# A change to a kernel

A Trainium2 kernel in raw Bass. Each change is traced through the code before it is run; then its result is given, and at the end why.

## The inputs

From the reference program:

~~~python
D_MODEL = 1024
BATCH = 1
SEQ = 512
DEPTH = 1
N_MIXERS = 2
N_HYENA_LAYERS = (DEPTH + N_MIXERS - 1) // N_MIXERS
N_NA_LAYERS = DEPTH // N_MIXERS
GRID_W = 64
RMS_EPS = 1e-6
HY_SHORT_CONV = 3
HY_EMB_DIM = 33
HY_N_BANDS = (HY_EMB_DIM - 1) // 2
HY_FILTER_WIDTH = 64
HY_FAST_DECAY_PCT = 0.3
HY_SLOW_DECAY_PCT = 1.5
HY_DECAY_TARGET = 1e-2
NA_HEADS = 16
NA_HEAD_DIM = D_MODEL // NA_HEADS
NA_KH = 8
NA_KW = 16
FFN_HIDDEN = -(-8 * D_MODEL // (3 * 256)) * 256
DEPTH_2 = 2
CHUNK = 64
N_MEM = 256
A_GROUPS = 4
A_GROUP_DIM = 128
A_WIDTH = A_GROUPS * A_GROUP_DIM
A_BLOCK = 128
FOX_HEADS = 8
FOX_HEAD_DIM = 64
FOX_WIDTH = FOX_HEADS * FOX_HEAD_DIM
Q_BLOCK = 128
POOL_WINDOWS = (2, 4, 8, 16)
POOL_GROUP_DIM = 128
POOL_WIDTH = len(POOL_WINDOWS) * POOL_GROUP_DIM
CONV_WIDTH = 512
CONV_K = 3
MIX_WIDTH = 1024
EVEN_IN = 2 * A_WIDTH + 3 * FOX_WIDTH + FOX_HEADS
ODD_IN = POOL_WIDTH + 3 * CONV_WIDTH
XA_HEADS = 4
XA_HEAD_DIM = 128
XA_WIDTH = XA_HEADS * XA_HEAD_DIM
def setup_inputs(seed=0):
    out = dict(first_inputs(seed))
    for name, value in second_inputs(seed + 1).items():
        if name != "x":
            out[name + "_2"] = value
    return out
def setup_inputs(seed=0):
    import zlib
    import numpy as np
    out = dict(_drawn_inputs(seed))
    spreads = {}
    factors = {'norm_ffn': 2.74,
     'hy_f_b1': 8.0,
     'hy_f_b2': 8.0,
     'hy_f_b3': 8.0,
     'hy_f_freq': 8.0,
     'g_xa_2': 8.0,
     'g_mem_2': 5.503,
     'xa_gq_2': 8.0,
     'xa_gk_2': 8.0,
     'e_g_qn_2': 6.017,
     'e_g_kn_2': 5.236,
     'o_s_pool_2': 2.932}
    for name, (base, spread) in spreads.items():
        noise = np.random.default_rng([zlib.crc32(name.encode()), seed]).standard_normal(out[name].shape)
        drawn = base * np.exp(spread * noise) if base else spread * noise
        out[name] = __import__('jax').numpy.asarray(drawn.astype(out[name].dtype))
    for name, factor in factors.items():
        out[name] = (out[name] * factor).astype(out[name].dtype)
    return out
~~~

## The kernel

This version passes the check below. Parts that the changes do not touch are left out, as marked.

~~~python
import math
from contextlib import ExitStack, contextmanager
import numpy as np
import concourse.bass as bass
from concourse import mybir
P = 128
T = 512
D = 1024
KT = D // P
TT = T // P
FF = -(-(8 * D) // (3 * 256)) * 256
FT = FF // P
# ... lines 13 to 25 left out
HALF = D // 2
# ... lines 27 to 101 left out
    def __init__(self, sem, step=1):
        self.sem, self.step, self.n, self.i, self.per = sem, step, 0, None, 0
# ... lines 104 to 106 left out
    def next(self, k=1):
        self.n += k
        return self.value()
@contextmanager
def counted_loop(eng, trips, counts):
# ... lines 112 to 116 left out
    for c, per in counts.items():
        assert c.n - start[c] == per, (c.sem, c.n - start[c], per)
        c.i, c.n = None, c.n + per * (trips - 1)
def build(nc, ins, out):
# ... lines 121 to 139 left out
    small = at("small", [P, 136])
# ... lines 141 to 187 left out
    s_hi = put("s_hi", [P, TT, HALF], F32R)
    s_lo = put("s_lo", [P, TT, HALF], F32R)
# ... lines 190 to 194 left out
    odd_part = late_h("odd_part", [P, 2, HALF])
    prod = late_h("prod", [P, 2, HALF])
    g_pm = at("g_pm", [P, 2, 2, 2, HALF], offset=tmp_at)
# ... lines 198 to 210 left out
    s_hi = [s_hi, at("s_hi1", [P, TT, HALF], F32R, offset=x_at)]
    s_lo = [s_lo, at("s_lo1", [P, TT, HALF], F32R, offset=x_at + 4 * TT * HALF)]
    x_again = at("x_again", [P, TT, D], offset=zpad_at)
    y_hi, y_lo, y_raw = [], [], []
    e_hi, e_lo, o_hi, o_lo = [[first, at(f"{name}1", [P, TT, HALF], F32R, offset=a_at + 4 * TT * HALF * i)]
                              for i, (name, first) in enumerate((("e_hi", e_hi), ("e_lo", e_lo), ("o_hi", o_hi), ("o_lo", o_lo)))]
    for half, start in enumerate((eo_at, a_at)):
# ... lines 218 to 243 left out
    assert pos[0] <= region + MIXED_AT
# ... lines 245 to 262 left out
    def turned(pt, p, qt, j=None):
        t, qs = pt[qt // 2][p % len(pt[qt // 2])], slice(qt % 2 * P, (qt % 2 + 1) * P)
# ... lines 265 to 280 left out
    assert pos[0] <= region + MIXED_AT
# ... lines 282 to 302 left out
    aux = ctx.enter_context(nc.psum_tensor("aux", [P, 4, 512], F32))
    def sem(name):
        return ctx.enter_context(nc.semaphore(name))
# ... lines 306 to 311 left out
    acc_free = sem("acc_free")
    aux_ready = sem("aux_ready")
    aux_free = sem("aux_free")
    act_input = sem("act_input")
    act_result = sem("act_result")
    act_step = sem("act_step")
    sine_ready = sem("sine_ready")
    z_ready, eo_formed, g_summed = sem("z_ready"), sem("eo_formed"), sem("g_summed")
    c_hi_ready, c_lo_ready = sem("c_hi_ready"), sem("c_lo_ready")
    late_eo_ready = sem("late_eo_ready")
    tap_sum = sem("tap_sum")
# ... lines 323 to 329 stand in the diff
    dve_step = sem("dve_step")
    out_done = sem("out_done")
    in_x = [sem(f"in_x{j}") for j in range(4)]
    in_ident, in_const, in_filter = sem("in_ident"), sem("in_const"), sem("in_filter")
    in_gain, in_param = sem("in_gain"), sem("in_param")
    in_half = [sem(f"in_half{h}") for h in range(2)]
# ... lines 336 to 342 left out
    assert DOWN[-1][1] == FT
# ... lines 344 to 347 left out
    mark, acc_mark = {}, {}
# ... lines 349 to 366 left out
    def half_inputs(eng, half):
        ch = slice(half * HALF, (half + 1) * HALF)
# ... lines 369 to 375 left out
    def _(pe):
        lo_seen, acc_freed, aux_freed = Count(w_lo_ready), Count(acc_free), Count(aux_free)
        inputs, squares, scaled = Count(pe_input), Count(sq_ready), Count(probs_scaled)
        n_acc, n_aux, scores = [0], [0], [0]
# ... lines 380 to 383 left out
        def open_acc(name=None):
            acc_mark[name] = n_acc[0]
            if n_acc[0] >= 4:
                pe.wait_ge(acc_free, acc_freed.next())
            n_acc[0] += 1
            return acc[:, (n_acc[0] - 1) % 4, :]
        def open_aux(name=None):
            if n_aux[0] >= 4:
                pe.wait_ge(aux_free, aux_freed.next())
            mark[name] = n_aux[0]
            n_aux[0] += 1
            return aux[:, (n_aux[0] - 1) % 4, :]
        def aux_result(name):
            pe.wait_ge(aux_free, mark[name] + 1)
# ... lines 398 to 409 left out
        def acc_result(name):
            pe.wait_ge(acc_free, acc_mark[name] + 1)
        def wide_block(r_hi, r_lo, kt=KT, outs=2, between=None, wait_from=KT, n=T, rows=P, name=None,
                       inside=None, each=None, low_from=KT):
# ... lines 414 to 434 left out
        def token_blocks(l_hi, l_lo, tiles, name=None, between=None, inside=None):
            banks = []
            for b in range(2):
                wh, wl = block_in(4, 512)
                for t in range(tiles):
# ... lines 440 to 443 left out
                    for k in range(4):
                        if t == 0 and k == 2:
                            second_half()
                        ts = slice(t * P, (t + 1) * P)
# ... lines 448 to 456 left out
        def stats(sums=sumsq, wait=True):
            if wait:
                pe.wait_ge(acc_free, n_acc[0] - 2)
            bank = open_aux("stats")
            nc.tensor.matmul(bank, ones[:, :], sums[:, :], start=True, stop=True).then_inc(aux_ready, 1)
        def stats_columns(*sums):
# ... lines 463 to 467 left out
            last.then_inc(aux_ready, 1)
        def transposes(name, parts, in_acc=False):
            bank = open_acc(name) if in_acc else open_aux(name)
            for j, part in enumerate(parts):
                n = part.shape[0]
                last = nc.tensor.transpose(bank[:, j * P:j * P + n], part, ident[0:n, 0:n])
            last.then_inc(acc_ready if in_acc else aux_ready, 1)
        def plain(name, l, r, rows=P, n=T):
            bank = open_aux(name)
            nc.tensor.matmul(bank[0:rows, 0:n], l, r, start=True, stop=True).then_inc(aux_ready, 1)
# ... lines 478 to 506 left out
        def taps(half, n):
# ... lines 508 to 511 left out
            for r in range(2):
# ... lines 513 to 516 left out
                nc.tensor.matmul(bank, h3[:, n * P:(n + 1) * P], f_wout[:, r, :], start=True, stop=True)\
                    .then_inc(aux_ready, 3 if last_taps and r else 1)
# ... lines 519 to 530 left out
        def signal(half, in_acc):
            for t in range(TT):
                par, j = t // 2, t % 2
                transposes(("s", half, t), [s_t[:, 4 * half + ct, 256 * j:256 * (j + 1)]
                                            .rearrange("c (n two) -> c two n", two=2)[:, par, :] for ct in range(4)],
                           in_acc=in_acc)
        def tap_norms():
            pe.wait_ge(tap_sum, 2 * TT)
# ... lines 539 to 544 stand in the diff
                                            start=True, stop=True)
            last.then_inc(aux_ready, 4)
        def forward(what, half, f, in_acc, middle=None):
            for par in range(2):
                if par and middle:
                    middle()
                for trig in range(2):
                    name = (what, half, f, 2 * par + trig)
                    if what == "G":
                        r_hi, r_lo = [tile[half] for tile in ((e_hi, e_lo), (o_hi, o_lo))[trig]]
                    else:
                        r_hi, r_lo = s_hi[half], s_lo[half]
                    bank = open_acc(name) if in_acc else open_aux(name)
                    cs = slice(256 * trig + P * f, 256 * trig + P * (f + 1))
                    for n in (2 * par, 2 * par + 1):
                        last = exact(bank, fwd_hi[:, n, cs], fwd_lo[:, n, cs], r_hi[:, n, :], r_lo[:, n, :],
                                     n == 2 * par, n == 2 * par + 1)
                    last.then_inc(acc_ready if in_acc else aux_ready, 1)
# ... lines 563 to 569 stand in the diff
                        ns = slice(256 * odd, 256 * (odd + 1))
                        for t in (j, 2 + j):
                            last = exact(banks[ct][:, ns], y_hi[half][:, 4 * odd + t, cs], y_lo[half][:, 4 * odd + t, cs],
                                         inv_hi[:, t, ns], inv_lo[:, t, ns], t == 0 and not odd, t == 3 and odd == 1)
                    if j == 1:
                        last.then_inc(acc_ready if in_acc else aux_ready, 1)
        pe.wait_ge(acc_free, 12)
        signal(0, False)
        fwd_hi, fwd_lo = block_in(TT, 512, whole=True)
        pe.wait_ge(eo_ready, 2 * TT)
        forward("G", 0, 0, True)
        tap_norms()
        aux_result(("s", 0, TT - 1))
        pe.wait_ge(acc_free, 24)
        forward("S", 0, 0, False, middle=lambda: signal(1, True))
        forward("G", 0, 1, True)
        forward("S", 0, 1, True)
        pe.wait_ge(eo_ready, 3 * TT)
        pe.wait_ge(late_eo_ready, TT)
        forward("G", 1, 0, False)
        acc_result(("s", 1, TT - 1))
        forward("S", 1, 0, False)
        forward("G", 1, 1, True)
# ... lines 593 to 603 left out
        def out_transposes(k, first):
            pe.wait_ge(acc_free, first + k + 1)
            transposes(("out", k), [x[:, k, t * P:(t + 1) * P] for t in range(TT)])
        def swiglu(last=False):
            wide_block(a_hi, a_lo, inside=stats, wait_from=0)
# ... lines 609 to 615 left out
            for pair in range(4):
                banks = []
                for k0, k1 in DOWN:
                    wh, wl = block_in(k1 - k0, 256)
                    for o in range(2):
                        if k0 == 0:
                            banks.append(open_acc())
                        cs = slice(o * P, (o + 1) * P)
# ... lines 624 to 644 left out
        def even_sums():
            pe.wait_ge(acc_free, n_acc[0] - 2)
            stats_columns(sumsq, tmp[4])
        def even_roots():
            operand()
            for first in (40, 44):
# ... lines 651 to 654 left out
                last.then_inc(aux_ready, 1)
        def gmlp(g):
# ... lines 657 to 660 left out
            last.then_inc(aux_ready, 1)
# ... lines 662 to 666 left out
        wide_block(a_hi, a_lo, inside=even_sums, wait_from=0)
# ... lines 668 to 670 left out
        token_blocks(a_hi, a_lo, TT, name="g")
# ... lines 672 to 678 left out
        token_blocks(a_hi, a_lo, TT, name="q", inside=gmlps)
# ... lines 680 to 683 left out
        token_blocks(a_hi, a_lo, TT, name="k", between=lambda: head_transposes("q", q_raw))
        token_blocks(a_hi, a_lo, TT, name="v", between=lambda: head_transposes("k", k_raw))
# ... lines 686 to 688 left out
        def mixed_values(p):
# ... lines 690 to 703 left out
            last.then_inc(aux_ready, 1)
# ... lines 705 to 733 left out
        banks = [open_acc(("mixed", o)) for o in range(2)]
# ... lines 735 to 752 left out
        def cross(layer):
# ... lines 754 to 757 left out
            def query_columns(first):
# ... lines 759 to 768 left out
                last.then_inc(aux_ready, 1 if first == 0 else 3)
# ... lines 770 to 784 left out
            def mix(h):
# ... lines 786 to 793 left out
                last.then_inc(aux_ready, 1)
# ... lines 795 to 852 left out
        wide_block(a_hi, a_lo, inside=stats, wait_from=0)
# ... lines 854 to 869 left out
    def _(dve):
        V = nc.vector
        acc_done, acc_read = Count(acc_ready), Count(acc_free)
        aux_done, aux_read = Count(aux_ready), Count(aux_free)
        to_act, from_act, to_pe, steps = Count(act_input), Count(act_result), Count(pe_input), Count(dve_step)
        n_acc, n_aux = [0], [0]
        inverted = Count(sums_inverted)
        taps_summed = Count(tap_sum)
        newest = [steps]
        def settle():
            if newest[0].n:
                dve.wait_ge(newest[0].sem, newest[0].value())
# ... lines 882 to 885 left out
        def step(ins):
            signal_with(ins, steps)
            settle()
        def for_act(ins):
            signal_with(ins, to_act)
        def for_pe(ins):
            signal_with(ins, to_pe)
        def acted(k=1):
            dve.wait_ge(act_result, from_act.next(k))
# ... lines 895 to 899 left out
        def free_acc(ins, again=False):
# ... lines 901 to 903 left out
        def take_aux():
            settle()
            dve.wait_ge(aux_ready, aux_done.next())
            n_aux[0] += 1
            return aux[:, (n_aux[0] - 1) % 4, :]
        def free_aux(ins, again=False):
# ... lines 910 to 955 left out
        def normed_sum(add, next_gain, after_second=None):
            late = []
            for k in range(KT):
                bank = take_acc()
                for_act(add(k, bank))
                settle()
# ... lines 962 to 971 left out
        for k in range(KT):
            bank, gain = take_aux(), par("norm_mix", k)
            acted()
            for_pe(V.scalar_tensor_tensor(a_lo[:, k, :], bank, gain, a_hi[:, k, :].bitcast(F32), ALU.mult, ALU.subtract))
            add_square(k, sumsq, tmp[k % 2], last=free_aux)
        free_aux(V.tensor_copy(param[:, :], take_aux()[:, 0:NCOL]), again=True)
        def layer_argument(j):
# ... lines 979 to 983 left out
            for part in TWO_PI:
                step(V.scalar_tensor_tensor(h, kbuf[:, :], -part, h, ALU.mult, ALU.add))
# ... lines 986 to 1001 left out
        def convolved(part, ct, e, bank):
            z, row = zbuf[e], part * KT + ct
            acted()
            step(V.scalar_tensor_tensor(bank, z[:, 1:T + 1], par("hy_conv_w", 24 + row), bank, ALU.mult, ALU.add))
            dst = (x0[:, ct, :], s_t[:, ct, :], bank)[part]
            ins = V.scalar_tensor_tensor(dst, z[:, 2:T + 2], par("hy_conv_w", 48 + row), bank, ALU.mult, ALU.add)
            if part == 2:
# ... lines 1009 to 1011 left out
        def taps(half, n):
            acted()
# ... lines 1014 to 1018 left out
            if half:
                dve.wait_ge(eo_ready, 2 * (n + 1))
            spare = 2 if (half, n) == (1, TT - 1) else 0
            aux_done.next(spare)
            aux_read.next(2 + spare)
            n_aux[0] += spare
            V.tensor_tensor(eo[:, 0, n, :], tap0[:, :], banks[1], ALU.add)
            signal_with(V.tensor_tensor(eo[:, 1, n, :], tap0[:, :], banks[1], ALU.subtract), pairs_formed)
        stats()
        for b in range(12):
            j, part = b // 3, b % 3
            bank = normed_z(part * KT + 2 * j, 0)
# ... lines 1031 to 1034 left out
            convolved(part, 2 * j, 0, bank)
            bank = normed_z(part * KT + 2 * j + 1, 1)
            convolved(part, 2 * j + 1, 1, bank)
        def take_four(in_acc):
            settle()
            done, count = (acc_done, n_acc) if in_acc else (aux_done, n_aux)
            dve.wait_ge(done.sem, done.next(4))
            assert count[0] % 4 == 0
            count[0] += 4
            return acc if in_acc else aux
        def free_four(ins, in_acc):
            freed = acc_read if in_acc else aux_read
# ... lines 1047 to 1057 stand in the diff
            V.tensor_tensor(g_pm[:, f, 1, :, :], banks[:, 0:2, :], odd_part[:, :, :], ALU.subtract)
            free_four(V.tensor_tensor(g_pm[:, f, 0, :, :], banks[:, 0:2, :], odd_part[:, :, :], ALU.add), in_acc)
        def both(bank):
            return bank.to_broadcast([P, 2, HALF])
        def signal_sums(in_acc, last=for_act):
            banks = take_four(in_acc)
            acted()
            step(V.tensor_tensor(banks[:, 2:4, :], banks[:, 0:2, :], odd_part[:, :, :], ALU.subtract))
            last(V.tensor_tensor(banks[:, 0:2, :], banks[:, 0:2, :], odd_part[:, :, :], ALU.add))
            settle()
        def sums_elsewhere(in_acc):
            done, freed, count = (acc_done, acc_read, n_acc) if in_acc else (aux_done, aux_read, n_aux)
# ... lines 1070 to 1096 stand in the diff
            k = 4 * half + ct
            bank = (take_acc() if in_acc else take_aux()).rearrange("p (two n) -> p two n", two=2)
            step(V.scalar_tensor_tensor(bank, bank, small[:, 32 + k:33 + k], by_parity(s_t[:, k, :]), ALU.mult, ALU.add))
            (free_acc if in_acc else free_aux)(V.tensor_tensor(by_parity(s_t[:, k, :]), bank, by_parity(x0[:, k, :]), ALU.mult))
        def gated_low(half, ct):
            k = 4 * half + ct
# ... lines 1103 to 1111 stand in the diff
                V.tensor_tensor(lo[1][:, n, :], eo[:, j, n, :], hi[1][:, n, :].bitcast(F32), ALU.subtract)\
                    .then_inc(late_eo_ready, 1)
        signal(1, True)
        signal_sums(False)
        sums_elsewhere(True)
        products(0, 0, False)
        signal_sums(True)
        products(0, 1, True)
        sums_elsewhere(False)
        signal_sums(False)
        products(1, 0, False)
# ... lines 1123 to 1128 stand in the diff
        gated(0, 0, False)
        for ct in range(1, 4):
            gated(0, ct, False)
            gated_low(0, ct - 1)
        gated_low(0, 3)
        for ct in range(4):
# ... lines 1135 to 1137 left out
        def hidden_pair(first):
            for j in range(2):
                free_acc(V.tensor_tensor(tmp[j][:, :], take_acc(), rstd[:, :], ALU.mult))
            for j in range(2):
                acted()
                free_acc(V.tensor_tensor(tmp[2 + j][:, :], take_acc(), rstd[:, :], ALU.mult), again=True)
                for_act(V.tensor_tensor(tmp[2 + j][:, :], tmp[2 + j][:, :], tmp[j][:, :], ALU.mult))
            for j in range(2):
                acted()
                halve(h_hi[:, first + j, :], h_lo[:, first + j, :], tmp[2 + j][:, :])
        def swiglu(finish):
            stats()
            hidden_pair(0)
            with counted_loop(dve, FT // 2 - 1, {acc_done: 4, acc_read: 4, to_act: 2, from_act: 4, to_pe: 2}) as i:
                hidden_pair(2 * i + 2)
            finish()
        def final_residual():
            gains = slice(COL["norm_final"], COL["norm_final"] + KT), slice(COL["g_mix_2"], COL["g_mix_2"] + KT)
            step(V.tensor_tensor(small[:, 80:80 + KT], param[:, gains[0]], param[:, gains[1]], ALU.mult))
            late = []
            for k in range(KT):
                bank = take_acc()
                for_act(V.tensor_tensor(x[:, k, :], x[:, k, :], bank, ALU.add))
                settle()
# ... lines 1162 to 1167 left out
            acted()
# ... lines 1169 to 1176 left out
        for j, ins in enumerate(newton(small[:, 40:48], small[:, 60:68], small[:, 68:76])):
            (for_pe if j == 2 else step)(ins)
            settle()
# ... lines 1180 to 1190 left out
        for t in range(TT):
            acted()
            step(V.tensor_reduce(row_small[:, 4 * t:4 * t + 4], tmp[t][:, :].rearrange("p (g c) -> p g c", g=4),
                                 axis=AX.X, op=ALU.add))
        root(row_small[:, 16:32], row_small[:, 0:16], P, (row_small[:, 32:48], row_small[:, 48:64]), psum=False, last=for_act)
        acc_read.next(TT)
        n_acc[0] += TT
        acc_done.next(TT)
        dve.wait_ge(acc_free, acc_read.value())
# ... lines 1200 to 1202 left out
        ins = V.tensor_tensor(gate[:, :], f_bank[0:8, :], rstd[0:8, :], ALU.mult)
        ins.then_inc(acc_free, 2)
        acc_read.next(2)
        newest[0] = acc_read
        settle()
        for_act(V.tensor_scalar(gate[:, :], gate[:, :], small[0:8, 0:1], None, ALU.add))
        step(V.memset(decay_r[:, :].bitcast(F32), 0.0))
        def decays():
            acted()
            f1 = tmp[4][0:8, :]
            step(V.scalar_tensor_tensor(gate[:, :], gate[:, :], 0.0, gate_log[:, :], ALU.min, ALU.subtract))
            step(V.tensor_tensor_scan(f1, ones[0:8, 0:1].to_broadcast([8, T]), gate[:, :], 0.0, ALU.mult, ALU.add))
            step(V.tensor_scalar(decay_r[0:8, :], f1, -1.0, None, ALU.mult))
            for r in (32, 96):
                step(V.scalar_tensor_tensor(decay_r[r:r + 8, :], f1, -1.0, decay_r[0:8, :].bitcast(F32), ALU.mult, ALU.subtract))
# ... lines 1218 to 1229 left out
        def normalized_heads(raw, first, end):
# ... lines 1231 to 1243 left out
            dve.wait_ge(acc_free, acc_read.next(end - first))
# ... lines 1245 to 1278 left out
        def next_aux():
            dve.wait_ge(aux_ready, aux_done.next())
# ... lines 1281 to 1283 left out
        for what, p, qt in FOX_DVE + [("O", PAIRS - 1, 0)]:
# ... lines 1285 to 1292 left out
            elif what == "R":
                dve.wait_ge(acc_free, exp_done[p, qt])
# ... lines 1295 to 1320 left out
        def cross(layer):
# ... lines 1322 to 1379 left out
            def inverse(h):
                dve.wait_ge(acc_free, exp_done[h])
# ... lines 1382 to 1391 left out
            def value_low(m):
# ... lines 1393 to 1397 left out
                else:
                    ins.then_inc(aux_free, 3)
# ... lines 1400 to 1496 left out
    def _(act):
        S = nc.scalar
        evac, results, steps, inputs = Count(acc_free), Count(act_result), Count(act_step), Count(act_input)
        outs_done, passed = Count(acc_ready), Count(w_passed)
        raw = [Count(r, 16) for r in raw_ready]
        n_split = [0]
        def split_next():
            b = n_split[0]
            if b >= len(block_outs):
                return
            act.wait_ge(raw_ready[b % 2], raw[b % 2].next())
            if b >= 2:
                outs = block_outs[b - 2]
                if outs:
                    act.wait_ge(acc_ready, outs_done.next(outs))
                else:
                    act.wait_ge(w_passed, passed.next())
            for half in BLK_HALVES:
                S.activation(w_hi[b % 2][:, half], w_raw[b % 2][:, half], ACT.Copy).then_inc(w_hi_ready, 1)
            n_split[0] += 1
        def result(ins):
            ins.then_inc(act_result, 1)
        def step(ins):
            ins.then_inc(act_step, 1)
            act.wait_ge(act_step, steps.next())
        def given(k=1):
            act.wait_ge(act_input, inputs.next(k))
        def evacuated(k=1):
            act.wait_ge(acc_free, evac.next(k))
        def new_x(k, gain, also=None):
# ... lines 1527 to 1529 left out
            result(S.activation(a_hi[:, k, :], x[:, k, :], ACT.Copy, scale=gain))
            if also:
                also(k)
            result(S.activation(bank, x[:, k, :], ACT.Square))
        def residual(gain, blocks=4, per=2, after_second=None):
            for b in range(blocks):
                for k in range(per * b, per * (b + 1)):
                    new_x(k, par(*gain(k)))
                    if k == per * (b + 1) - 1:
                        split_next()
# ... lines 1540 to 1543 left out
        def sine(j):
            act.wait_ge(aux_free, mark[("layer", j)] + 1)
            S.activation(h3[:, :] if j == 2 else hbuf[:, :], hbuf[:, :], ACT.Sin).then_inc(sine_ready, 1)
        for k in range(KT):
            if k == 2:
                split_next()
            n = mark[("x", k)]
            act.wait_ge(aux_ready, n + 1)
            if k >= 2:
                act.wait_ge(aux_free, n - 1)
            S.activation(tmp[k % 2][:, :], aux[:, n % 4, :], ACT.Square)
            if k == 0:
                act.wait_ge(aux_free, n)
            result(S.activation(a_hi[:, k, :], aux[:, n % 4, :], ACT.Copy, scale=par("norm_mix", k)))
        split_next()
        sine(0)
        def windows(half, n):
# ... lines 1561 to 1565 left out
            result(ins_)
        def even_odd_hi(half, n):
            S.activation(e_hi[half][:, n, :], eo[:, 0, n, :], ACT.Copy)
            S.activation(o_hi[half][:, n, :], eo[:, 1, n, :], ACT.Copy).then_inc(eo_hi_ready, 1)
        def tap_halves(half, n):
            last = mark[("taps", half, n, 1)]
# ... lines 1572 to 1575 left out
            S.activation(tap_abs[1][:, :], aux[:, last % 4, :], ACT.Abs)                .then_inc(aux_free, 4 if (half, n) == (1, TT - 1) else 2)
# ... lines 1577 to 1580 left out
        for b in range(12):
            j, part = b // 3, b % 3
            for e in range(2):
                if e:
                    if b == 0:
                        split_next()
                    if b in (1, 2):
                        sine(b)
                    if b - 1 in TAPS_AFTER:
                        tap_halves(*TAPS_AFTER[b - 1])
                row = part * KT + 2 * j + e
                act.wait_ge(z_ready, 2 * b + e + 1)
# ... lines 1593 to 1599 stand in the diff
        def banks_of(name):
            if name in acc_mark:
                act.wait_ge(acc_ready, acc_mark[name] + 1)
                return acc
            act.wait_ge(aux_ready, mark[name] + 1)
            return aux
        def freed(name):
            if name in acc_mark:
                act.wait_ge(acc_free, acc_mark[name] + 1)
# ... lines 1609 to 1619 stand in the diff
                S.activation(s_t[:, k, :], s_t[:, k, :], ACT.Copy, scale=par("hy_skip", k))
        def odd_copy(what, half, f):
            banks = banks_of((what, half, f, 3))
# ... lines 1623 to 1631 stand in the diff
                if odd:
                    freed(("S", half, f, 3))
                ts = slice(4 * odd + f, 4 * odd + 4, 2)
                S.activation(y_hi[half][:, ts, :], y_raw[half][:, ts, :], ACT.Copy).then_inc(y_hi_ready, 1)
        def gated_high(half, ct):
            freed(("y", half, ct))
            k = 4 * half + ct
            ins_ = S.activation(c_hi[:, k, :], s_t[:, k, :], ACT.Copy)
            result(ins_) if half == 0 else ins_.then_inc(c_hi_ready, 1)
        signal(0)
# ... lines 1642 to 1653 stand in the diff
        act.wait_ge(g_summed, 1)
        odd_copy("S", 0, 1)
        act.dma_start(x_again[:, :, :], ins["x"][0].rearrange("(t p) d -> p t d", p=P)).then_inc(in_x_again, 16)
        filter_copy(1, 0, False)
        act.wait_ge(g_summed, 2)
        odd_copy("S", 1, 0)
        spectrum_high(0, 1)
        filter_copy(1, 1, True)
        act.wait_ge(g_summed, 3)
        odd_copy("S", 1, 1)
        for k in range(KT):
            n = mark[("x again", k)]
            act.wait_ge(aux_ready, n + 1)
            S.activation(x[:, k, :], aux[:, n % 4, :], ACT.Copy).then_inc(aux_free, 1)
        spectrum_high(1, 0)
        split_next()
        spectrum_high(1, 1)
        for half in range(2):
            for ct in range(4):
                if (half, ct) == (1, 3):
                    split_next()
# ... lines 1675 to 1677 left out
        def hidden_pair(first):
            for j in range(2):
                if j:
                    split_next()
                evacuated()
                result(S.activation(tmp[j][:, :], tmp[j][:, :], ACT.Silu))
            for j in range(2):
                if j:
                    split_next()
                evac.next()
                given()
                result(S.activation(h_hi[:, first + j, :], tmp[2 + j][:, :], ACT.Copy))
        def swiglu(each):
            hidden_pair(0)
            before = n_split[0]
            with counted_loop(act, FT // 2 - 1, {raw[0]: 1, raw[1]: 1, outs_done: 4, evac: 4, inputs: 2}) as i:
                hidden_pair(2 * i + 2)
            n_split[0] = before + 2 * (FT // 2 - 1)
            for pair in range(4):
                split_next()
                split_next()
                for k in (2 * pair, 2 * pair + 1):
                    each(k)
                split_next()
# ... lines 1702 to 1710 left out
        split_next()
        for i in range(4):
            if i == 3:
                split_next()
            evacuated()
            S.activation(u_t[:, i, :], tmp[i][:, :], ACT.Gelu_apprx_tanh)
        S.activation(ident_r[:, :], ident, ACT.Copy)
        for i, scale in ((0, 0.0), (1, 1.0), (2, 0.0)):
            S.activation(masks[:, i * P:(i + 1) * P], c("mask", P) if scale else ident, ACT.Copy, scale=scale)
        act.wait_ge(in_even, 16 * 4)
        S.activation(sel_r[:, :], sel_raw[:, :], ACT.Copy)
        split_next()
        for t in range(TT):
            if t == TT - 1:
                split_next()
            n = acc_mark[("g", t)]
            act.wait_ge(acc_ready, n + 1)
            S.activation(g_tok[:, t, :], acc[:, n % 4, :], ACT.Gelu_apprx_tanh, scale=small[:, 40 + t:41 + t]).then_inc(acc_free, 1)
            act.wait_ge(acc_free, n + 1)
            result(S.activation(tmp[t][:, :], g_tok[:, t, :], ACT.Square))
        evac.next(TT)
        given()
        for t in range(TT):
            for g in range(4):
                v = g_tok[:, t, g * P:(g + 1) * P]
                ins_ = S.activation(v, v, ACT.Copy, scale=row_small[:, 16 + 4 * t + g:17 + 4 * t + g])
            ins_.then_inc(g_scaled, 1)
        split_next()
# ... lines 1739 to 1742 left out
        result(S.activation(gate_log[:, :], gate_log[:, :], ACT.Ln, bias=1.0))
        def spatial_high(g):
            act.wait_ge(aux_free, mark[("gmlp", g)] + 1)
            result(S.activation(ye_hi[:, g, :], u_t[:, g, :], ACT.Copy))
        def raw_squares(name, raw, first, end):
            for t in range(first, end):
                n = acc_mark[(name, t)]
                act.wait_ge(acc_ready, n + 1)
                result(S.activation(tmp[t][:, :], acc[:, n % 4, :], ACT.Square))
                act.wait_ge(acc_free, n)
                S.activation(raw[:, t, :], acc[:, n % 4, :], ACT.Copy).then_inc(acc_free, 1)
        def heads_high(name, hi, gain):
            for i in range(PAIRS):
                n = mark[(name, i)]
                act.wait_ge(aux_ready, n + 1)
# ... lines 1758 to 1782 left out
        for what, p, qt in FOX_PE + [("O", PAIRS - 1, 0)]:
            n = P * (qt + 1)
            if what == "S":
                given()
                for j in range(2):
# ... lines 1788 to 1790 left out
                    S.activation(prob_e[j][qt][:, :], bank, ACT.Exp, bias=small[:, 8 + i:9 + i],
                                 accum_out=small[:, 16 + i:17 + i]).then_inc(acc_free, 1)
            elif what == "T":
                for j in range(1 if qt < 2 else 2):
                    m = mark[("T", p, qt, j)]
                    act.wait_ge(aux_ready, m + 1)
                    result(S.activation(turned(pt_hi, p, qt, j), from_bank(aux[:, m % 4, :], qt), ACT.Copy))
            else:
                m = mark[("O", p)]
                act.wait_ge(aux_ready, m + 1)
# ... lines 1801 to 1803 left out
        def memory(layer):
# ... lines 1805 to 1809 left out
            for j in range(4):
                n = mark[("mem", layer, j)]
                act.wait_ge(aux_ready, n + 1)
# ... lines 1813 to 1819 left out
        def cross(layer):
# ... lines 1821 to 1824 left out
            def aux_bank(name):
                n = mark[name]
                act.wait_ge(aux_ready, n + 1)
# ... lines 1828 to 1832 left out
            def exponentials(h, parts=(0, 1)):
                for j in parts:
# ... lines 1835 to 1848 left out
                    ins_.then_inc(acc_free, 1)
# ... lines 1850 to 1858 left out
            split_next()
            query(0)
            query(1)
            split_next()
            for m in range(2):
                bank = aux_bank(("key", layer, m))
                result(S.activation(xk_hi[:, :, m * P:(m + 1) * P], bank.rearrange("p (h c) -> p h c", h=XH), ACT.Copy,
# ... lines 1866 to 1869 left out
            split_next()
            exponentials(1)
            split_next()
# ... lines 1873 to 1875 left out
            for m in range(2):
                act.wait_ge(values_ready, 2 * layer + m + 1)
                result(S.activation(xv_hi[:, m, :], aux[:, mark[("value", layer, m)] % 4, :], ACT.Copy,
# ... lines 1879 to 1885 left out
            split_next()
# ... lines 1887 to 1893 left out
        split_next()
        split_next()
        evac.next(4)
        for j in range(2):
            split_next()
            split_next()
            evac.next(4)
            if j == 0:
                for g in range(4):
                    n = mark[("pool", g)]
                    act.wait_ge(aux_ready, n + 1)
                    result(S.activation(yo_hi[:, g, :], aux[:, n % 4, :], ACT.Copy, scale=par("o_s_pool_2", g)))
            for e in range(2):
                if e and j == 0:
                    split_next()
                evacuated()
                result(S.activation(yo_hi[:, 4 + 2 * j + e, :], tmp[2 + e][:, :], ACT.Copy))
            if j:
                split_next()
# ... lines 1913 to 1917 left out
    def _(pool):
# ... lines 1919 to 1921 left out
        def lo_half(s):
            for half in BLK_HALVES:
                pool.wait_ge(w_hi_ready, hi_seen.next())
                nc.gpsimd.tensor_tensor(w_lo[s][:, half], w_raw[s][:, half], w_hi[s][:, half].bitcast(F32), ALU.subtract)\
                    .then_inc(w_lo_ready, 1)
        def add_taps(half, n):
            pool.wait_ge(aux_free, mark[("taps", half, n, 1)] + 1)
# ... lines 1929 to 1935 left out
        def even_odd_lo(half, n):
            pool.wait_ge(eo_hi_ready, eo_seen.next())
            for hi, lo, j in ((e_hi, e_lo, 0), (o_hi, o_lo, 1)):
                nc.gpsimd.tensor_tensor(lo[half][:, n, :], eo[:, j, n, :], hi[half][:, n, :].bitcast(F32), ALU.subtract)\
                    .then_inc(eo_ready, 1)
        steps, eo_seen = Count(pool_step), Count(eo_hi_ready)
        lo_half(0)
        lo_half(1)
        for b in range(12):
            if b - 1 in TAPS_AFTER:
                half, n = TAPS_AFTER[b - 1]
# ... lines 1947 to 1955 stand in the diff
                                        ALU.subtract).then_inc(y_lo_ready, 1)
        def filter_sums(half, f, freed, marks):
            pool.wait_ge(freed, marks[("G", half, f, 3)] + 1)
            nc.gpsimd.tensor_tensor(g_pm[:, f, 1, :, :], g_pm[:, f, 0, :, :], odd_part[:, :, :], ALU.subtract)
            nc.gpsimd.tensor_tensor(g_pm[:, f, 0, :, :], g_pm[:, f, 0, :, :], odd_part[:, :, :], ALU.add)\
                .then_inc(g_summed, 1)
# ... lines 1962 to 1967 stand in the diff
        spectrum_low(0, 1)
        filter_sums(1, 1, acc_free, acc_mark)
        spectrum_low(1, 0)
        lo_half(0)
        spectrum_low(1, 1)
        for ct in range(4):
            k = 4 + ct
            pool.wait_ge(c_hi_ready, ct + 1)
            nc.gpsimd.tensor_tensor(c_lo[:, k, :], s_t[:, k, :], c_hi[:, k, :].bitcast(F32), ALU.subtract).then_inc(c_lo_ready, 1)
        lo_half(1)
        def lo_blocks(first, end):
            if first % 2:
                lo_half(1)
                first += 1
            if end - first > 1:
                with counted_loop(pool, (end - first) // 2, {hi_seen: 4}):
                    for s in range(2):
                        lo_half(s)
            if end > first and end % 2:
                lo_half(0)
# ... lines 1988 to 2013 left out
    def _(sp):
# ... lines 2015 to 2089 left out
        for k in range(KT):
            sp.wait_ge(aux_free, mark[("out", k)] + 1)
# ... lines 2092 to 2101 left out
    arrays, ins = {}, {}
# ... lines 2103 to 2105 left out
        ins[name] = nc.dram_tensor(f"in_{name}", a.shape, _mybir.dt.from_np(a.dtype), kind="ExternalInput").ap()
# ... lines 2107 to 2110 left out
~~~

## The check

Each version is built for the chip and then run in the instruction-level simulator with its race detector on. The run must end, and the outputs must be finite and agree with the reference within bounds. A version can fail by a data race, a semaphore race, a deadlock, NaN or inf, wrong values, a read of memory that it has not written, or a refusal by the build. The simulator fills memory that was never written with NaN and refuses most reads of bytes that still belong to an earlier tile.

## Change 1, to the kernel above

~~~diff
--- before.py
+++ after.py
@@ -323,7 +323,7 @@
     eo_hi_ready = sem("eo_hi_ready")
     eo_ready = sem("eo_ready")
     y_hi_ready = sem("y_hi_ready")
-    y_lo_ready = sem("y_lo_ready")
+    y_lo_ready, y_lo_late = sem("y_lo_ready"), sem("y_lo_late")
     pool_step = sem("pool_step")
     sq_ready = sem("sq_ready")
     pe_input = sem("pe_input")
@@ -539,6 +539,7 @@
             for j in range(3):
                 open_aux(("no norm", j))
             bank = open_aux("norms")
+            assert mark["norms"] % 4 == 3
             for h, sums in enumerate((sumsq, sq)):
                 for ct in range(4):
                     last = nc.tensor.matmul(bank[:, 4 * h + ct:4 * h + ct + 1], sums[:, ct * P:(ct + 1) * P], ones[:, 0:1],
@@ -563,7 +564,10 @@
         def inverse(half, in_acc):
             banks = [open_acc(("y", half, ct)) if in_acc else open_aux(("y", half, ct)) for ct in range(4)]
             for j in range(2):
-                pe.wait_ge(y_lo_ready, 2 * (2 * half + j + 1))
+                last_part = (half, j) == (1, 1)
+                pe.wait_ge(y_lo_ready, 2 * (2 * half + j + 1) - last_part)
+                if last_part:
+                    pe.wait_ge(y_lo_late, 1)
                 for ct in range(4):
                     cs = slice(ct * P, (ct + 1) * P)
                     for odd in range(2):
@@ -1047,11 +1051,17 @@
             ins.then_inc(freed.sem, 4)
             freed.next(4)
             newest[0] = freed
+        def free_two(ins, in_acc):
+            freed = acc_read if in_acc else aux_read
+            ins.then_inc(freed.sem, 2)
+            freed.next(2)
+            newest[0] = freed
         def signal(half, in_acc):
             banks = take_four(in_acc)
-            acted()
-            free_four(V.tensor_tensor(s_lo[half][:, :, :], banks[:, :, :], s_hi[half][:, :, :].bitcast(F32), ALU.subtract),
-                      in_acc)
+            for b in (slice(0, 2), slice(2, 4)):
+                acted()
+                free_two(V.tensor_tensor(s_lo[half][:, b, :], banks[:, b, :], s_hi[half][:, b, :].bitcast(F32), ALU.subtract),
+                         in_acc)
         def filter_sums(f, in_acc):
             banks = take_four(in_acc)
             acted()
@@ -1070,27 +1080,30 @@
             done.next(4)
             freed.next(4)
             count[0] += 4
-        def products(half, f, in_acc, inside=None):
+        def products(half, f, in_acc):
             banks = acc if in_acc else aux
             raw = y_raw[half]
             if (half, f) != (0, 0):
                 dve.wait_ge(g_summed, 2 * half + f)
-            for sign in range(2):
-                if sign and inside:
-                    inside()
+            for sign in (1, 0):
                 b = 2 * sign
                 g = g_pm[:, f, sign, :, :]
                 step(V.tensor_tensor(prod[:, :, :], both(banks[:, b:b + 1, :]), g, ALU.mult))
                 step(V.tensor_tensor(banks[:, b:b + 2, :], both(banks[:, b + 1:b + 2, :]), g, ALU.mult))
-                re, im = (prod[:, 0, :], prod[:, 1, :]) if sign else (banks[:, 1, :], banks[:, 0, :])
+                re, im = (banks[:, 3, :], banks[:, 2, :]) if sign else (prod[:, 0, :], prod[:, 1, :])
                 V.tensor_tensor(re, prod[:, 0, :], banks[:, b + 1, :], ALU.subtract)
-                step(V.tensor_tensor(im, prod[:, 1, :], banks[:, b, :], ALU.add))
+                ins = V.tensor_tensor(im, prod[:, 1, :], banks[:, b, :], ALU.add)
+                if sign:
+                    step(ins)
+                else:
+                    free_two(ins, in_acc)
+                    settle()
             if f == 0:
                 dve.wait_ge(acc_ready, acc_mark[("G", half, 1, 3)] + 1)
-            V.tensor_tensor(raw[:, f, :], banks[:, 1, :], prod[:, 0, :], ALU.add)
-            for_act(V.tensor_tensor(raw[:, 2 + f, :], banks[:, 0, :], prod[:, 1, :], ALU.add))
-            V.tensor_tensor(raw[:, 4 + f, :], banks[:, 1, :], prod[:, 0, :], ALU.subtract)
-            free_four(V.tensor_tensor(raw[:, 6 + f, :], banks[:, 0, :], prod[:, 1, :], ALU.subtract), in_acc)
+            V.tensor_tensor(raw[:, f, :], prod[:, 0, :], banks[:, 3, :], ALU.add)
+            for_act(V.tensor_tensor(raw[:, 2 + f, :], prod[:, 1, :], banks[:, 2, :], ALU.add))
+            V.tensor_tensor(raw[:, 4 + f, :], prod[:, 0, :], banks[:, 3, :], ALU.subtract)
+            free_two(V.tensor_tensor(raw[:, 6 + f, :], prod[:, 1, :], banks[:, 2, :], ALU.subtract), in_acc)
         def by_parity(ap):
             return ap.rearrange("p (n two) -> p two n", two=2)
         def gated(half, ct, in_acc):
@@ -1103,9 +1116,12 @@
             acted()
             halve(c_hi[:, k, :], c_lo[:, k, :], s_t[:, k, :])
         signal(0, False)
-        norms = take_four(False)[:, 3, 0:8]
-        free_four(V.reciprocal(small[:, 32:40], norms), False)
+        aux_done.next(4)
+        aux_read.next(4)
+        n_aux[0] += 4
+        dve.wait_ge(aux_free, mark["norms"] + 1)
         filter_sums(0, True)
+        step(V.reciprocal(small[:, 32:40], small[:, 32:40]))
         for n in (2, 3):
             dve.wait_ge(eo_hi_ready, TT + n + 1)
             for hi, lo, j in ((e_hi, e_lo, 0), (o_hi, o_lo, 1)):
@@ -1123,6 +1139,10 @@
         sums_elsewhere(True)
         signal_sums(True, last=step)
         products(1, 1, True)
+        ts = slice(5, 8, 2)
+        dve.wait_ge(y_hi_ready, 8)
+        V.tensor_tensor(y_lo[1][:, ts, :], y_raw[1][:, ts, :], y_hi[1][:, ts, :].bitcast(F32), ALU.subtract)\
+            .then_inc(y_lo_late, 1)
         aux_done.next(KT)
         aux_read.next(KT)
         n_aux[0] += KT
@@ -1593,7 +1613,7 @@
                 evac.next()
                 result(S.activation(acc[:, (2 * b + e) % 4, :], zbuf[e][:, 0:T], ACT.Identity,
                                     bias=small[:, 104 + row:105 + row], scale=par("hy_conv_w", row)))
-            if b:
+            if 0 < b < 11:
                 split_next()
             if b in TAPS_AFTER:
                 windows(*TAPS_AFTER[b])
@@ -1609,11 +1629,13 @@
             else:
                 act.wait_ge(aux_free, mark[name] + 1)
         def signal(half):
-            banks = banks_of(("s", half, TT - 1))
-            if half:
-                act.wait_ge(eo_ready, 3 * TT)
-                act.wait_ge(late_eo_ready, TT)
-            result(S.activation(s_hi[half][:, :, :], banks[:, :, :], ACT.Copy))
+            for part in range(2):
+                banks = banks_of(("s", half, 2 * part + 1))
+                if half and part == 0:
+                    act.wait_ge(eo_ready, 3 * TT)
+                    act.wait_ge(late_eo_ready, TT)
+                b = slice(2 * part, 2 * part + 2)
+                result(S.activation(s_hi[half][:, b, :], banks[:, b, :], ACT.Copy))
         def skips(half):
             for ct in range(4):
                 k = 4 * half + ct
@@ -1623,9 +1645,10 @@
             result(S.activation(odd_part[:, :, :], banks[:, 2:4, :], ACT.Copy))
         def filter_copy(half, f, in_acc):
             given()
+            banks = banks_of(("G", half, f, 1))
+            S.activation(g_pm[:, f, 0, :, :], banks[:, 0:2, :], ACT.Copy).then_inc(acc_free if in_acc else aux_free, 2)
             banks = banks_of(("G", half, f, 3))
-            S.activation(g_pm[:, f, 0, :, :], banks[:, 0:2, :], ACT.Copy)
-            S.activation(odd_part[:, :, :], banks[:, 2:4, :], ACT.Copy).then_inc(acc_free if in_acc else aux_free, 4)
+            S.activation(odd_part[:, :, :], banks[:, 2:4, :], ACT.Copy).then_inc(acc_free if in_acc else aux_free, 2)
         def spectrum_high(half, f):
             given()
             for odd in range(2):
@@ -1642,12 +1665,15 @@
         even_odd_hi(1, 0)
         even_odd_hi(1, 1)
         odd_copy("G", 0, 0)
+        act.wait_ge(aux_ready, mark["norms"] + 1)
+        S.activation(small[:, 32:40], aux[:, mark["norms"] % 4, 0:8], ACT.Copy).then_inc(aux_free, 4)
         even_odd_hi(1, 2)
         even_odd_hi(1, 3)
         skips(0)
         freed(("G", 0, 0, 3))
         signal(1)
         odd_copy("S", 0, 0)
+        split_next()
         filter_copy(0, 1, True)
         skips(1)
         spectrum_high(0, 0)
@@ -1947,9 +1973,10 @@
                 add_taps(half, n)
                 if half == 0:
                     even_odd_lo(0, n)
-            lo_half(b % 2)
+            if b < 11:
+                lo_half(b % 2)
         def spectrum_low(half, f):
-            for odd in range(2):
+            for odd in range(1 if (half, f) == (1, 1) else 2):
                 ts = slice(4 * odd + f, 4 * odd + 4, 2)
                 pool.wait_ge(y_hi_ready, y_seen.next())
                 nc.gpsimd.tensor_tensor(y_lo[half][:, ts, :], y_raw[half][:, ts, :], y_hi[half][:, ts, :].bitcast(F32),
@@ -1962,6 +1989,7 @@
         y_seen = Count(y_hi_ready)
         for n in range(2):
             even_odd_lo(1, n)
+        lo_half(1)
         filter_sums(0, 1, acc_free, acc_mark)
         spectrum_low(0, 0)
         filter_sums(1, 0, aux_free, mark)
~~~

### Trace

1. Hunks in order.
   - New semaphore `y_lo_late`.
   - An assert that norms sit in aux bank 3.
   - `inverse` waits for 7 on `y_lo_ready` plus 1 on `y_lo_late` for its last part.
   - DVE gets `free_two`, and `signal` is split into two bank pairs.
   - `products` takes sign 1 first, keeps that sign in banks 2 and 3, and frees banks 0 and 1 early.
   - The norms bank is copied by ACT into `small[:,32:40]`, and the reciprocal is taken in place.
   - DVE forms `y_lo[1]` tiles 5 and 7.
   - One weight split and its low half move later on ACT and Pool.
   - ACT `signal` and `filter_copy` are split by bank pair; `filter_copy` frees 2 and 2.
   - Pool `spectrum_low(1, 1)` makes one trip.

2. `y_lo` counts. Pool adds 2, 2, 2, 1 to `y_lo_ready`, reaching 7. `inverse` waits for 2, 4, 6 and 8-1=7, then for `y_lo_late` 1. `slice(5, 8, 2)` is odd=1, f=1, the tiles Pool skips. DVE waits for `y_hi_ready` 8, which ACT posts after `freed(("S", 1, 1, 3))`, so the raw writes have finished. This closes.

3. `products` values. At sign 1, bank 3 becomes re1 and bank 2 becomes im1. At sign 0, `prod` holds re0 and im0. Sums and differences read re0±re1 and im0±im1, as before. Each tensor_tensor has one PSUM input. After `free_two` only banks 2 and 3 are touched, so PE may write banks 0 and 1 without a bank collision. The values hold.

4. Norms. The three `no norm` opens and the `norms` open wait for all four frees of s0, and PE then posts 4 on `aux_ready`. ACT copies bank 3 and adds 4 to `aux_free`. DVE waits for `mark["norms"] + 1`, a full group since the mark is 3 mod 4. The in-place reciprocal therefore reads written bytes, and `step` settles it before `gated`. Can this deadlock? ACT reaches the copy after `odd_copy("G", 0, 0)`, whose matmuls precede `tap_norms` on PE and do not need DVE's later work. No cycle appears.

5. Weight split. ACT splits blocks 0 and 1 before the loop, 2 at b=0, and now 3 to 12 in the loop; block 13 comes after `odd_copy("S", 0, 0)`. Pool's skipped b=11 was `lo_half(1)`, block 13 in slot 1, now taken before `filter_sums(0, 1)`. ACT's split precedes `filter_copy(0, 1)`, so Pool is fed in order. Block 12 (slot 0) serves the forward transform. SP's load lines are left out.

6. Split `signal`. ACT posts two results and DVE takes two `acted()`. The first pair is freed after ACT and DVE have both read it. PE waits for the mark of `("s", half, TT - 1)` plus 1, the fourth free, reached only by the second pair. For half 1, the `eo_ready` and `late_eo_ready` waits stand ahead of the first write into `s_hi[1]`.

7. Question: with pairs freed separately, can a later group's release stand in for a missing second pair? PE opens bank by bank, so a group's first two banks may fill while the previous group still owes 2.
   - G(0,1) after s1 in acc: `filter_copy(0, 1)` starts with `given()`, posted by `signal_sums(False)` after `take_four` has settled s1's frees. Ordered.
   - G(1,0) after S(0,0) in aux: `given()` is from `signal_sums(True)`, after `products(0, 0)` settled. Ordered.
   - G(1,1) after S(0,1) in acc: `given()` is from the S(1,0) sums, after `products(0, 1)` settled. Ordered.

8. The next aux group after S(1,0) is "x again": DVE's `aux_done.next(KT)` comes after S(1,0) and before `gated(0, 0, False)`. Let F be the aux_free total before S(1,0) is released. `products(1, 0)` raises it to F+2 with the sign-0 `free_two`, then waits for `acc_ready` of G(1,1), runs four operations and raises it to F+4. Before the change it went from F to F+4 at once.
   PE opens "x again" 0 and 1 at F+1 and F+2, and 2 and 3 at F+3 and F+4. ACT copies 0 and 1 with `.then_inc(aux_free, 1)` each. If those land first, F+2 becomes F+4 and PE may write banks 2 and 3, which `products` still reads.

9. Does a wait order ACT's copies after the second `free_two` of `products(1, 0)`? Before the loop ACT passes `filter_copy(1, 1, True)`, whose `given()` is the S(1,0) `signal_sums`, ahead of `products(1, 0)`. Then `g_summed` 3 comes from Pool's `filter_sums(1, 1)`, which needs only G(1,1) and `spectrum_low(0, 1)`. `odd_copy("S", 1, 1)` needs only PE's S(1,1), whose banks `filter_copy` released. The `given()` belonging to `products(1, 0)` is in `spectrum_high(1, 0)`, after the x copies. No printed wait supplies the order. DVE has four operations left while Pool, PE and ACT work through a longer chain, so the usual timing favours the right order, but timing is not an ordering. The Trainium skill's overview page says that engines run in parallel and synchronize only through semaphores.

10. PE's lines around "x again" (593 to 603) are left out; a wait there on the whole of S(1,0)'s release would close this. The old code needed none, since its single release of 4 covered all banks, and the diff adds none in that region.

11. Weighing: values, counts, norms copy and split move all close. The remaining fault is the wait for F+3 on `aux_free`, which either DVE's second release or ACT's x copies can meet. The forecast is a semaphore race, with doubt from the unprinted PE lines; a bank conflict would only follow from it.

Verdict before the run: it fails with a semaphore race (chance of passing: 42 in 100).

### Result

The version failed with a semaphore race.

~~~text
SemaphoreRace: PE (I-1214) waits for semaphore $109 aux_free >= 51, which can be met by DVE (I-7762) (incremented it to 52) and also by Activation (I-10248) (incremented it to 53), Activation (I-10250) (incremented it to 54): on hardware the wait may pass after either.
~~~

## Trying a fix

Step 8 found this fault: with F = 48, PE's wait for `aux_free` 51 opens "x again" 2. DVE's second `free_two` reaches 52, and Activation's x copies to 53 and 54 can meet it instead. Activation needs a wait for `("S", 1, 0, 3)` before those copies, since step 9 found none.

~~~diff
--- before.py
+++ after.py
@@ -1688,4 +1688,5 @@
         act.wait_ge(g_summed, 3)
         odd_copy("S", 1, 1)
+        freed(("S", 1, 0, 3))
         for k in range(KT):
             n = mark[("x again", k)]
~~~

`freed(("S", 1, 0, 3))` waits for `aux_free` 52, so every x copy's increment follows both DVE releases, and 51 can be met by DVE alone. No count changes. DVE's `products(1, 0)` needs only `g_summed` 2 and the acc group G(1, 1), both independent of the x copies, so no cycle appears. The other paired releases are ordered by `given()` or `g_summed`. The left-out PE and SP lines may still hide a second fault. Chance of passing: 80 in 100.

The patched version passed the check.

The run confirms that `freed(("S", 1, 0, 3))` cures the race; the first x copies can no longer overlap the end of `products(1, 0)`. The patched version was not run on a chip. That 51 opens "x again" 2 rests on left-out PE lines. "The other paired releases are ordered by `given()` or `g_summed`" is false: for `signal(0)`, ACT's wait on `aux_ready` for "norms" orders them.

## Why change 1 failed

The deciding rule is behind the message: an increment that a wait did not count, but that can meet the wait in place of one that it counted, must be ordered after the wait or after the increments that the wait counted. ACT's first two x copies were ordered after neither. Before the change, `free_four` took `aux_free` from 48 to 52 at once, so no ACT increment could come between.

On a chip, if DVE is late and ACT's first two x copies come before its second release, PE can write bank 2 while DVE still reads it; the Trainium skill's PSUM page says such a collision raises an error and mostly gives readers wrong data. Whether timing ever reaches that is not run.

The trace in hindsight. The forecast was right. Step 8 decided it, and step 9 found no wait that orders ACT's copies after the second release; the result confirms both. Steps 5 and 10 touched left-out lines: SP's loads, and PE's lines around "x again". The message settles step 10's doubt, since no wait there closes the race. Step 7's three groups, closed by `given()`, are not named in the message, and the patched version passed with them as they stood.

To carry over. When one release of several banks is split into parts on a shared counting semaphore, check whether another engine's increments for the next group can arrive between the parts and satisfy a wait meant for the last part.
